# Gated layer with depthwise convolution and stick-breaking attention, normalised and projected

A Trainium2 kernel in Tile, and a series of changes to it. Each change is traced through the code, then its result is given.

The sequence is handled in four chunks of 512 tokens. For each chunk TensorE forms projections from high and low float32r parts, and the results feed a convolution branch, attention over the chunk itself and all earlier chunks, and an output projection with normalisation and residual. In `attention` each unit is one head and one key chunk: scores go to PSUM tiles of tag `T`, ScalarE applies a sigmoid, VectorE scans into a `pr` tile, `flip` transposes the four `pr` tiles of a unit into `ah` and `al`, and `gather` multiplies those with the values. Python generators are interleaved by `merge` on a cost model (`Clock`), which only chooses the order of issue; `when` defers work, and `room` runs deferred work that names the oldest tile of a tag before that tag is taken again. Tile supplies the semaphores and gives out slots at first write.

## The inputs

The reference program's inputs, by name, type and shape:

~~~text
x: float32 [1, 2048, 1024]
meta_tokens: float32 [16, 1024]
pre_norm_g: float32 [1, 1024]
post_norm_g: float32 [1, 1024]
w_in: float32 [1, 1024, 3584]
conv_w: float32 [1, 31, 512]
conv_b: float32 [1, 512]
conv_ln_g: float32 [1, 512]
conv_ln_b: float32 [1, 512]
w_pw2: float32 [1, 512, 512]
b_pw2: float32 [1, 512]
w_out: float32 [1, 1024, 1024]
~~~

## The kernel

This version passes the check below. Parts that the changes do not touch are left out, as marked.

~~~python
from collections import deque
from contextlib import ExitStack
import numpy as np
import concourse.bass as bass
import concourse.tile as tile
from concourse import mybir
from concourse._compat import with_exitstack
from concourse.masks import make_identity
F32 = mybir.dt.float32
F32R = mybir.dt.float32r
BF16 = mybir.dt.bfloat16
AF = mybir.ActivationFunctionType
ALU = mybir.AluOpType
PSUM = bass.MemoryType.PSUM
DRAM = bass.MemoryType.DRAM
P = 128
D = 1024
KD = D // P
SEQ = 2048
NM = 16
TC = 512
NCH = SEQ // TC
NTB = TC // P
CC = 512
NJ = CC // P
NH = 8
HD = 64
CW = 31
HIST = CW - 1
NPROJ = 3584
OC = 256
MS = NM + 1
SCALE = HD ** -0.5
EV, WB, RAWS, PR, EHL = 6, 4, 2, 9, 4
APART = (), (), (2, 3), (1, 2, 3)
LAGS, LEAD = 1.5, 0.2
TAP, APART_TAP = 0.67, 1.25
EARLY = 6
LAG = 3
WINDOW = 10.0
BANKS = {"mm": 2, "T": 4, "av": 1, "cv": 1}
G_A, G_B, G_CG, G_Q, G_K, G_V, G_SG = (4 * i for i in range(7))
def slab_keys():
    for g in range(NPROJ // P):
        for k in range(0, KD, 4):
            yield "w_in", g * P, P, k
    for j in range(NJ):
        yield "w_pw2", j * P, P, 0
    for n in range(0, D, OC):
        for k in range(0, KD, 2):
            yield "w_out", n, OC, k
SHARES = (29.8, 172.7), (73.1, 217.8), (116.0, 217.8), (160.4, 138.3)
def extent(ap):
    return ap.offset, ap.offset + sum((n - 1) * abs(d) for d, n in list(ap.ap)[1:])
class Clock:
    def __init__(self):
        self.ready, self.used, self.free, self.rings, self.bufs = {}, {}, {}, {}, {}
        self.dma = 0.0
        self.soon = []
    def writers(self, ap, before=None):
        return [e for e in self.soon if e.touches(e.outs, ap) and (not before or e.n < before)]
    def readers(self, ap):
        return [e for e in self.soon if e.touches(e.ins, ap)]
    def at(self, ap, before=None):
        late = self.writers(ap, before)
        if late:
            return max(e.at() for e in late) + 1.5
        parts = self.ready.get(ap.name)
        if not parts:
            return 0.0
        lo, hi = extent(ap)
        hit = [t for o, t in parts.items() if lo <= o <= hi]
        return max(hit or parts.values())
    def take(self, tag, bufs, name):
        ring = self.rings.setdefault(tag, deque())
        self.bufs[tag] = bufs
        if len(ring) == bufs:
            self.free[name] = self.used.get(ring.popleft(), 0.0)
        ring.append(name)
    def oldest(self, tag, bufs):
        ring = self.rings.get(tag, ())
        return ring[0] if len(ring) == bufs else None
    def next_free(self, tag, n=1):
        ring = self.rings.get(tag, ())
        late = [0.0]
        for name in list(ring)[: max(0, n - (self.bufs.get(tag, n) - len(ring)))]:
            late.append(self.used.get(name, 0.0))
            late += [e.at() + 1.5 for e in self.soon if name in e.names]
        return max(late)
class Later:
    count = 0
    def __init__(self, clock, what, ins, outs, engine, date, room):
        self.clock, self.what, self.ins, self.outs = clock, what, ins, outs
        self.engine, self.date, self.room = engine, date, room
# ... lines 95 to 108 left out
    def at(self):
        t = max([self.date] + [self.clock.at(a, self.n) for a in self.ins])
        if self.room:
            t = max(t, self.clock.next_free(self.room))
        return t
class Engine:
    def __init__(self, clock, engine, cost, wait, run):
        self.clock, self.engine, self.cost, self.wait, self.run = clock, engine, cost, wait, run
        self.now = self.work = 0.0
        self.gap = None
    def __getattr__(self, name):
        call = getattr(self.engine, name)
        def issue(out, *args, **kw):
# ... lines 122 to 130 left out
            near = [a for a in ins if a.space != DRAM]
            when = max([c.at(a) for a in near] + [c.free.get(out.name, 0.0)]) + self.wait
            if self.gap:
                self.gap(when)
# ... lines 135 to 150 left out
def pe_cost(name, n, kw):
    return max(4.5e-3 + n * 4.41e-4, 0.108 if n >= 64 else 0.06), 0.19
def dve_cost(name, n, kw):
    if "scan" in name:
        return 0.06 + 2.21e-3 * n, 0.085
    return (0.06 if name == "tensor_tensor" else 0.125) + 1.055e-3 * n, 0.085
def act_cost(name, n, kw):
    extra = sum(hasattr(kw.get(k), "ap") for k in ("scale", "bias")) * 0.08
    return 0.07 + 8.33e-4 * n + extra + (0.15 if "accum_out" in kw else 0.0), 0.1
def pool_cost(name, n, kw):
# ... lines 161 to 165 left out
def sp_cost(name, n, kw):
    return 0.42, 0.0
class Stream:
    def __init__(self, pieces, engine):
        self.pieces, self.engine, self.done = pieces, engine, 0.0
        self.need = next(pieces, None)
    def at(self):
        return self.need() if self.need else float("inf")
    def go(self):
        before = self.engine.work
        self.need = next(self.pieces, None)
        self.done += self.engine.work - before
@with_exitstack
def trunk(ctx: ExitStack, tc: tile.TileContext, x, meta, cpack, post_g, wpack, out):
    nc = tc.nc
    w_in, w_pw2, w_out = "w_in", "w_pw2", "w_out"
    clock = Clock()
    soon = clock.soon
    def run(e):
        if e in soon:
            soon.remove(e)
            e.what()
    def force(mark):
        for e in clock.writers(mark):
            run(e)
    def when(what, ins, outs=(), engine=None, date=0.0, tag=None):
        soon.append(Later(clock, what, ins, outs, engine, date, tag))
    pe = Engine(clock, nc.tensor, pe_cost, 0.15, run)
    dve = Engine(clock, nc.vector, dve_cost, 0.04, run)
    act = Engine(clock, nc.scalar, act_cost, 0.04, run)
    pool = Engine(clock, nc.gpsimd, pool_cost, 0.04, run)
    sp = Engine(clock, nc.sync, sp_cost, 0.0, run)
    def in_us(t, what, ins=(), outs=()):
        when(what, ins, outs, date=pe.now + t)
    slab_at = {key: wpack[i] for i, key in enumerate(slab_keys())}
    const = ctx.enter_context(tc.tile_pool(name="const", bufs=1))
    sb = ctx.enter_context(tc.tile_pool(name="sb", bufs=1))
    ps = ctx.enter_context(tc.tile_pool(name="ps", bufs=1, space=PSUM))
    dr = ctx.enter_context(tc.tile_pool(name="dr", bufs=1, space=DRAM))
    hold = set()
    def room(tag, bufs):
        while True:
            old = clock.oldest(tag, bufs)
            assert old not in hold, old
            late = [e for e in soon if old in e.names]
            if not late:
                return
            run(late[0])
    def T(tag, shape, bufs, dt=F32):
        room(tag, bufs)
        t = sb.tile(shape, dt, tag=tag, name=tag, bufs=bufs)
        clock.take(tag, bufs, t.name)
        return t
    def PT(tag, shape):
        bufs = BANKS[tag]
        room(tag, bufs)
        t = ps.tile(shape, F32, tag=tag, name=tag, bufs=bufs)
        clock.take(tag, bufs, t.name)
        return t
    def need(*aps, tag=None, given=None, evs=0):
        def at():
            if given and not given():
                return 1e6
            t = max([clock.at(a) for a in aps] + [0.0])
            if tag:
                t = max(t, clock.next_free(tag))
            if evs:
                t = max(t, clock.next_free("ev", evs) - 1.0)
            return t + 0.1
        return at
    ident = const.tile([P, P], F32, name="ident")
    make_identity(nc, ident)
    cp = const.tile([P, NJ * CW + KD + 4 * NJ], F32, name="cp")
    cw = cp[:, 0 : NJ * CW].rearrange("p (j w) -> p j w", w=CW)
    o = NJ * CW
    preg = cp[:, o : o + KD]
    o += KD
    convb = cp[:, o : o + NJ]
    lng = cp[:, o + NJ : o + 2 * NJ]
    lnb = cp[:, o + 2 * NJ : o + 3 * NJ]
    bpw = cp[:, o + 3 * NJ : o + 4 * NJ]
    nhalf = const.tile([P, 1], F32, name="nhalf")
    nc.gpsimd.memset(nhalf, -0.5)
    tri = const.tile([P, TC], F32, name="tri")
    nc.gpsimd.memset(tri, 0.0)
    one = nc.gpsimd.to_reg(1.0)
    nc.gpsimd.affine_select(
        tri[:, TC - P :], tri[:, TC - P :], pattern=[[-1, P]], compare_op=ALU.is_gt, fill=one,
        base=0, channel_multiplier=1,
    )
    vcol = [const.tile([P, NJ, NTB], F32, name=f"vcol{i}") for i in range(2)]
    zcol = const.tile([P, 1], F32, name="zcol")
    nc.gpsimd.memset(zcol, 0.0)
    vm = const.tile([P, 2, NJ, P], F32R, name="vm")
    km = const.tile([P, 2, NJ, 2 * NM], F32R, name="km")
    zt = const.tile([P, TC], F32, name="zt")
    cm = const.tile([P, NTB, NH, MS], F32, name="cm")
    sgm = const.tile([P, NTB, NH, MS], F32, name="sgm")
    ct = [const.tile([P, HIST + TC], F32, name=f"ct{j}") for j in range(NJ)]
    def clear():
        for j in range(NJ):
            nc.gpsimd.memset(ct[j][:, 0 : HIST - NM], 0.0)
        nc.gpsimd.memset(km.bitcast(F32), 0.0)
        nc.gpsimd.memset(vm.bitcast(F32), 0.0)
        nc.gpsimd.memset(cm, 0.0)
        nc.gpsimd.memset(sgm, 0.0)
    kscr = dr.tile([NH, 2, HD, NM + SEQ], F32, name="kscr")
    qscr = dr.tile([NJ, 2, P, NM + SEQ], F32, name="qscr")
    vscr = dr.tile([NJ, NM + SEQ, 2 * P], F32, name="vscr")
    sscr = dr.tile([NCH, NJ, P, TC], F32, name="sscr")
    gscr = dr.tile([NCH, NJ, P, TC], F32, name="gscr")
    u_now = []
    xs = {}
    taps, taps_apart = deque(), deque()
    def step():
        for e in list(soon):
            if e in soon and e.at() <= pe.now + LEAD and (
                e.engine is None or e.engine.now <= pe.now + LAGS
            ):
                run(e)
        while taps and dve.now + TAP <= pe.now + LAGS:
            tap()
        while taps_apart and pool.now + APART_TAP <= pe.now + LAGS:
            tap_apart()
    def tap():
        if next(taps[0], None) is None:
            taps.popleft()
    def tap_apart():
        if next(taps_apart[0], None) is None:
            taps_apart.popleft()
    def fill_gap(when):
        dve.gap = None
        while taps and dve.now + TAP <= when:
            tap()
        dve.gap = fill_gap
    dve.gap = fill_gap
    def rstd_of(acc, n, eps, rows=P, cols=1):
        v = T("st1", [P, cols], 4)
        pool.tensor_scalar(v[:rows], acc[:rows], 1.0 / n, eps, op0=ALU.mult, op1=ALU.add)
        r = T("st2", [P, cols], 8)
        pool.tensor_tensor(
            r[:rows], v[:rows], nhalf[:rows].to_broadcast([rows, cols]), op=ALU.pow
        )
        return r
    def ev():
        return T("ev", [P, 1 + NM + TC], EV)[:, : NM + TC]
    def sumsq(t, rows=P):
        junk = T("ev", [P, D], EV, BF16)
        acc = T("st0", [P, 1], 4)
        act.activation(junk[:rows], t, AF.Square, accum_out=acc[:rows])
        return acc
    def split(y, hi, lo, eng=pool, then=None):
        def high():
            act.activation(hi, y, AF.Copy)
            when(low, [hi, y], [lo])
        def low():
            eng.tensor_tensor(lo, y, hi.bitcast(F32), op=ALU.subtract)
            if then:
                then()
        when(high, [y], [hi, lo])
    def finish_off(pieces):
        while True:
            try:
                next(pieces)
# ... lines 330 to 332 left out
        def cols(g):
            for j in range(NJ):
                yield w_in, (g + j) * P, P, 0, KD
# ... lines 336 to 342 left out
        def out_specs(k0, k1):
            for n in range(0, D, OC):
                yield w_out, n, OC, k0, k1
# ... lines 346 to 363 left out
    wscr = dr.tile([len(again), P, 2, 4 * P], F32, name="wscr")
# ... lines 365 to 381 left out
    def load_raw():
        while todo_raw and len(raws) < RAWS:
# ... lines 384 to 387 left out
            raws.append([raw, 0])
    def prepare(most=WB):
        while most and todo_w:
            if tags.count("w") < WB:
                tag, bufs = "w", WB
            elif not (raws or todo_raw) and tags.count("wr") < RAWS:
                tag, bufs = "wr", RAWS
            else:
                return
            tags.append(tag)
            most -= 1
            key, n, kept, save = todo_w.popleft()
            both = T(tag, [P, 2, 4 * P], bufs, F32R)[:, :, :n]
            if kept:
                sp.dma_start(both.bitcast(F32), place[key][:, :, :n])
            else:
                if not raws:
                    load_raw()
                raw, i = raws[0]
                def keep_it(key=key, both=both):
                    when(
                        lambda: pool.dma_start(place[key], both.bitcast(F32)), [both[:, 1]]
                    )
                split(raw[:, i], both[:, 0], both[:, 1], then=keep_it if save else None)
                raws[0][1] += 1
                if i:
                    raws.popleft()
                    in_us(2.0, load_raw)
            ready.append(
                (key, [both[:, i].rearrange("p (k n) -> p k n", n=key[2]) for i in range(2)])
            )
    def release():
        held.pop()
        tags.popleft()
        prepare()
    def weights(w, n0, cols=P, ka=0, kb=KD):
        parts = []
        for k0 in range(ka, kb, 4 * P // cols):
            if not ready:
                prepare()
            key, both = ready.popleft()
            held.append(key)
            assert key == (w, n0, cols, k0)
            parts.append(both)
        return parts
    def mm3(w, mh, ml, nk, n, last=True, given=None):
        pt = None
        for k0 in range(0, nk, 2):
# ... lines 436 to 452 left out
    def segs(c, with_meta):
        if c == 0 and with_meta:
            h = (NM + TC) // 2
            return [(0, h), (h, h)]
        return [(NM, TC)]
    def new_u():
        u_now[:] = [T(n, [P, KD, NM + TC], 1, F32R) for n in ("uh", "ul")]
    def load_meta():
        m = T("q2", [P, D], 2)[:NM]
        sp.dma_start(m, meta)
        sp.dma_start(cp, cpack)
        return m
    def meta_norm(m):
        r = rstd_of(sumsq(m, NM), D, 1e-6, NM)
        dve.tensor_scalar(m, m, r[:NM], None, op0=ALU.mult)
    def meta_in(m):
        uh, ul = u_now
        yield need(m, tag="T")
        pt = PT("T", [P, KD, NM])
        for k in range(KD):
            pe.transpose(pt[:, k, :], m[:, k * P : (k + 1) * P], ident[:NM, :NM])
        t = ev()[:, : KD * NM].rearrange("p (k n) -> p k n", n=NM)
        dve.tensor_tensor(
            t, pt, preg.unsqueeze(2).to_broadcast([P, KD, NM]), op=ALU.mult
        )
        hi = uh[:, :, 0:NM]
        act.activation(hi, t, AF.Copy)
        dve.tensor_tensor(ul[:, :, 0:NM], t, hi.bitcast(F32), op=ALU.subtract)
        keep["meta"] = True
    def tok():
        return T("tok", [P, 2, D], 2)
    def load_in(c, half):
        t = tok()
        for b in range(2):
            t0 = c * TC + (2 * half + b) * P
            sp.dma_start(t[:, b], x[t0 : t0 + P, :])
            xs[c, 2 * half + b] = t[:, b]
        for b in range(2):
            norm_in(c, 2 * half + b)
    def norm_in(c, tb):
        t = xs[c, tb]
        def measure():
            acc = sumsq(t)
            when(lambda: rate(acc), [acc])
        def rate(acc):
            r = rstd_of(acc, D, 1e-6)
            when(lambda: scale(r), [r, t], [t])
        def scale(r):
            dve.tensor_scalar(t, t, r, None, op0=ALU.mult)
            keep["scaled", c, tb] = True
        when(measure, [t], tag="ev")
    def turn_in(c):
        if c:
            yield need(given=lambda: ("gates", c - 1) in keep)
            new_u()
        uh, ul = u_now
        keep["turned", c] = 0
        yield need(given=lambda: all(("scaled", c, tb) in keep for tb in range(NTB)))
        for k in range(KD):
            yield need(*(xs[c, tb] for tb in range(NTB)), tag="T")
            pt = PT("T", [P, TC])
            for tb in range(NTB):
                pe.transpose(
                    pt[:, tb * P : (tb + 1) * P], xs[c, tb][:, k * P : (k + 1) * P], ident
                )
            g = preg[:, k : k + 1]
            act.activation(uh[:, k, NM:], pt, AF.Copy, scale=g)
            dve.scalar_tensor_tensor(
                ul[:, k, NM:], pt, g, uh[:, k, NM:].bitcast(F32), op0=ALU.mult, op1=ALU.subtract
            )
            keep["turned", c] = k + 1
    def proj(c, g, evac, with_meta):
        yield need(given=lambda: ("turned", c) in keep and (c or "meta" in keep))
        w = weights(w_in, g * P)
        uh, ul = u_now
        for o, n in segs(c, with_meta):
            pt = yield from mm3(
                w, lambda k: uh[:, k, o : o + n], lambda k: ul[:, k, o : o + n], KD, n,
                o + n == NM + TC,
                (lambda k: k < keep["turned", c]) if keep["turned", c] < KD else None,
            )
            evac(pt, o, n)
    def qk_proj(c, g, scr, with_meta):
        for j in range(NJ):
            o0 = 0 if (with_meta and c == 0) else NM
            hilo = []
            def ev_qk(pt, o, n):
                if not hilo:
                    hilo.extend(T("ehl", [P, NM + TC], EHL, F32R) for _ in range(2))
                hi, lo = hilo
                act.activation(hi[:, o : o + n], pt, AF.Copy)
                dve.tensor_tensor(
                    lo[:, o : o + n], pt, hi[:, o : o + n].bitcast(F32), op=ALU.subtract
                )
            yield from proj(c, g + j, ev_qk, with_meta)
            hi, lo = hilo
            def store(j=j, hi=hi, lo=lo):
# ... lines 550 to 575 left out
    def in_proj(c):
        base = HIST - NM
        for j in range(NJ):
            sgb = []
            def ev_b(pt, o, n):
                if not sgb:
                    sgb.append(T("ehl", [P, NM + TC], EHL))
                act.activation(sgb[0][:, o : o + n], pt, AF.Sigmoid)
            def ev_a(pt, o, n):
                if c > 0:
                    dve.tensor_copy(ct[j][:, 0:HIST], ct[j][:, TC : TC + HIST])
                dve.tensor_tensor(
                    ct[j][:, base + o : base + o + n], pt, sgb[0][:, o : o + n], op=ALU.mult
                )
            yield from proj(c, G_B + j, ev_b, True)
            yield from proj(c, G_A + j, ev_a, True)
            if j in APART[c]:
                taps_apart.append(conv_apart(c, j))
            else:
                taps.append(conv(c, j))
        yield from qk_proj(c, G_K, kscr, True)
        yield from values(c)
        yield from qk_proj(c, G_Q, qscr, False)
    def values(c):
        for j in range(NJ):
# ... lines 601 to 613 left out
            def differences(vt, j):
# ... lines 615 to 621 left out
                if c == 0:
                    when(lambda: turn(dv, j, NM, 0, 1), [dv], ["v"], tag="T")
            def turn(dv, j, rows, t0, nb):
                pt = PT("T", [P, NTB, P])[:rows, :nb]
                for b in range(nb):
# ... lines 627 to 667 left out
    def sb_gate(c):
        for j in range(NJ):
            def ev_g(pt, o, n):
                sg = ev()[:, :TC]
                act.activation(sg, pt, AF.Sigmoid)
                dve.tensor_tensor(sg, pt, sg, op=ALU.mult)
                when(lambda j=j: sp.dma_start(gscr[c, j], sg), [sg], ["g"])
            yield from proj(c, G_SG + j, ev_g, False)
# ... lines 676 to 690 left out
    def conv_apart(c, j):
        acc = T("acc", [P, TC], 4)
        def product(w):
            pd = T("pd", [P, TC], 2)
            act.activation(pd, ct[j][:, w : w + TC], AF.Copy, scale=cw[:, j, w : w + 1])
            return pd
# ... lines 697 to 704 left out
        accs[c][j] = acc
    def conv_norm(c, accs, sw, xh):
        scaled = []
        def summed():
            if len(accs) == NJ:
                return pe.now
            return max(dve.now, pool.now, pe.now) + 2.0 if taps or taps_apart else 1e6
        yield summed
        while taps:
            tap()
        while taps_apart:
            tap_apart()
        def scale(tb, mv):
            r = rstd_of(mv[:, 1:2], 1, 1e-5)
            def times():
                dve.tensor_scalar(xh[tb], xh[tb], r, None, op0=ALU.mult)
                scaled.append(tb)
            when(times, [xh[tb], r], [xh[tb]])
        for tb in range(NTB):
            yield need(*(accs[j][:, tb * P : (tb + 1) * P] for j in range(NJ)), tag="T")
            pt = PT("T", [P, CC])
            for j in range(NJ):
                pe.transpose(
                    pt[:, j * P : (j + 1) * P], accs[j][:, tb * P : (tb + 1) * P], ident
                )
            st = T("bst", [P, 6], 3)
            dve.bn_stats(st, pt)
            mv = T("bmv", [P, 2], 5)
            dve.bn_aggr(mv, st)
            dve.tensor_scalar(xh[tb], pt, mv[:, 0:1], None, op0=ALU.subtract)
            when(lambda tb=tb, mv=mv: scale(tb, mv), [mv])
        yield need(given=lambda: len(scaled) == NTB)
        for j in range(NJ):
            yield need(*xh, tag="T", evs=1)
            pt = PT("T", [P, TC])
            for tb in range(NTB):
                pe.transpose(
                    pt[:, tb * P : (tb + 1) * P], xh[tb][:, j * P : (j + 1) * P], ident
                )
            g, b = lng[:, j : j + 1], lnb[:, j : j + 1]
            sg, y = ev()[:, :TC], accs[j]
            act.activation(sg, pt, AF.Sigmoid, scale=g, bias=b)
            act.activation(y, pt, AF.Identity, scale=g, bias=b)
            hi = T("mixs", [P, TC], 8, F32R)
            lo = T("mixs", [P, TC], 8, F32R)
            def swish(y, sg, hi, lo):
                dve.tensor_tensor(y, y, sg, op=ALU.mult)
                split(y, hi, lo)
            when(lambda a=(y, sg, hi, lo): swish(*a), [y, sg], [hi, lo])
            sw.append((hi, lo))
    def conv_gate(c, gates):
        for j in range(NJ):
            def ev_g(pt, o, n):
                act.activation(gates[j], pt, AF.Sigmoid)
                dve.tensor_tensor(gates[j], pt, gates[j], op=ALU.mult)
            yield from proj(c, G_CG + j, ev_g, False)
        keep["gates", c] = True
    def conv_out(c, sw, gates, mixc):
        yield need(given=lambda: len(sw) == NJ)
        for j in range(NJ):
            w = weights(w_pw2, j * P, P, 0, NJ)
            pt = yield from mm3(w, lambda k: sw[k][0], lambda k: sw[k][1], NJ, TC)
            y = gates[j] if j < NJ - 1 else ev()[:, :TC]
            dve.scalar_tensor_tensor(
                y, pt, bpw[:, j : j + 1], gates[j], op0=ALU.add, op1=ALU.mult
            )
            hi = T("mixc", [P, TC], 8, F32R)
            lo = T("mixc", [P, TC], 8, F32R)
            split(y, hi, lo)
            mixc.append((hi, lo))
        keep["conv", c] = True
    def load_q(c, h):
        force("q")
        q2 = T("q2", [P, 2, TC], 2, F32R)
        rows = slice(h % 2 * HD, (h % 2 + 1) * HD)
        for half in range(2):
            sp.dma_start(
                q2[half * HD : (half + 1) * HD].bitcast(F32),
                qscr[h // 2, :, rows, NM + c * TC : NM + (c + 1) * TC].rearrange("i p s -> p i s"),
            )
        return dict(q2=q2, prev=[None] * NTB)
    def load_k(h, kc):
        force("k")
        s0 = NM + kc * TC
        kk = T("kk", [P, TC], 2, F32R)
        sp.dma_start(
            kk.bitcast(F32), kscr[h, :, :, s0 : s0 + TC].rearrange("l d s -> (l d) s")
        )
        return kk
    def load_first(c, force=False):
        if ("first", c) not in keep and (force or (("q", c) in keep and ("z", c - 1) in keep)):
            keep["first", c] = load_q(c, 0), load_k(0, c)
    def attention(c, mixs):
        heads = {}
        def load_v(h, kc):
            if kc == c:
                force("v")
            s0, e = NM + kc * TC, h % 2
            vk = T("vk", [P, NTB, P], 2, F32R)
            sp.dma_start(
                vk.bitcast(F32),
                vscr[h // 2, s0 : s0 + TC, e * P : (e + 1) * P].rearrange(
                    "(b p) d -> p b d", p=P
                ),
            )
            return vk
        def weigh(u, r):
            h, kc, diag, kk = u["h"], u["kc"], u["diag"], u["kk"]
            hd = heads[h]
            prev = hd["prev"]
            wd = P * (r + 1) if diag else TC
            wz = max(wd, 256)
            z = PT("T", [P, TC])
            for i in range(2):
                pe.matmul(
                    z[:, :wz], hd["q2"][:, i, r * P : (r + 1) * P], kk[:, :wz],
                    start=(i == 0), stop=(i == 1),
                )
            act.activation(z[:, :wd], z[:, :wd], AF.Sigmoid, scale=-SCALE)
            pr = T("pr", [P, TC], PR)
            dve.tensor_tensor_scan(
                pr[:, :wd][:, ::-1], z[:, :wd][:, ::-1],
                tri[:, TC - wd :][:, ::-1] if diag else zcol.to_broadcast([P, TC]),
                1.0 if diag else prev[r][:, 0:1],
                op0=ALU.mult, op1=ALU.max,
            )
            prev[r] = pr
            u["a"].append(pr)
            if kc == 0:
                when(
                    lambda: pool.tensor_copy(cm[:, r, h, NM : NM + 1], pr[:, 0:1]), [pr], [cm]
                )
        def flip(u, b):
            r0 = b if u["diag"] else 0
            pt = PT("T", [P, TC])
            for r in range(r0, NTB):
                pe.transpose(
                    pt[:, r * P : (r + 1) * P], u["a"][r][:, b * P : (b + 1) * P], ident
                )
            ah = T("ah", [P, TC], 3, F32R)
            act.activation(ah[:, r0 * P :], pt[:, r0 * P :], AF.Copy)
            al = T("al", [P, TC], 3, F32R)
            dve.tensor_tensor(
                al[:, r0 * P :], pt[:, r0 * P :], ah[:, r0 * P :].bitcast(F32), op=ALU.subtract
            )
            u["at"].append((ah, al))
        def gather(u, b):
            r0 = b if u["diag"] else 0
            ah, al = u["at"][b]
            if u["diag"] and b == 0:
                heads[u["h"]]["av"] = PT("av", [P, TC])
            av = heads[u["h"]]["av"]
            first = u["diag"] and b == 0
            last = u["kc"] == 0 and b == NTB - 1
            v = u["vk"][:, b, :]
            pe.matmul(av[:, r0 * P :], v, ah[:, r0 * P :], start=first, stop=False)
            pe.matmul(av[:, r0 * P :], v, al[:, r0 * P :], start=False, stop=last)
            if last:
                finish(u["h"])
        def needs_of(u, b):
            first = u["diag"] and b == 0
            late = c == NCH - 1 and u["h"] >= EARLY and u["kc"] == 0 and b == NTB - 1
            return need(
                *u["at"][b], u["vk"], tag="av" if first else None,
                evs=2 if u["kc"] == 0 and b == NTB - 1 and not late else 0,
                given=(lambda: "s" in keep) if late else None,
            )
        def finish(h):
# ... lines 873 to 881 left out
            else:
# ... lines 883 to 885 left out
                def total():
                    pool.tensor_tensor(tmp, tmp, oth, op=ALU.add)
                    pool.dma_start(sscr[c, h // 2, m : m + HD], tmp)
                    keep["total", c, h] = True
                when(total, [tmp, oth], [tmp, "s"])
            del heads[h]
        order = [(h, kc) for h in range(NH) for kc in range(c, -1, -1)]
        load_first(c, True)
        heads[0], kk = keep["first", c]
        done = None
        flips = deque()
        pend = []
        fin = None
        for i in range(len(order) + 1):
            u = None
            if i < len(order):
                h, kc = order[i]
                u = dict(h=h, kc=kc, diag=kc == c, kk=kk, a=[], at=[])
                if i + 1 < len(order):
                    if order[i + 1][0] != h:
                        heads[h + 1] = load_q(c, h + 1)
                    kk = load_k(*order[i + 1])
            for b in range(NTB if u else len(flips)):
                if b == 1 and not u and c == NCH - 1:
                    fin = meta_keys(c, EARLY, NH, mixs)
                    next(fin)
                if u:
                    yield need(heads[u["h"]]["q2"], u["kk"], tag="T")
                    weigh(u, b)
                if len(pend) >= LAG:
                    yield needs_of(*pend[0])
                    gather(*pend.pop(0))
                if u and b == NTB - 1:
                    u["vk"] = load_v(u["h"], u["kc"])
                if flips and (b or not u or flips[0][0] is not done):
                    f = flips.popleft()
                    yield need(*f[0]["a"], tag="T")
                    flip(*f)
                    pend.append(f)
            if u:
                flips.extend((u, b) for b in range(NTB))
            if i == len(order) - 1:
                keep["z", c] = True
                load_first(c + 1)
            if i == 1:
                force(zt)
                yield need(zt, tag="T")
                pt = PT("T", [P, NTB, NH, NM])
                for r in range(NTB):
                    pe.transpose(
                        pt[:, r].rearrange("p h s -> p (h s)"), zt[:, r * P : (r + 1) * P], ident
                    )
                dve.tensor_copy(sgm[:, :, :, 0:NM], pt)
                pool.memset(sgm[:, :, :, NM:], 0.0)
                if c == 0:
                    in_us(15.0, meta_v, outs=[vm])
            done = u
        for p in pend:
            yield needs_of(*p)
            gather(*p)
        if fin:
            yield from fin
    def meta_keys(c, h0, h1, mixs):
        hs = slice(h0, h1)
# ... lines 950 to 971 left out
        def bring(j):
            sp.dma_start(given[j][1], sscr[c, j])
            sp.dma_start(given[j][0], gscr[c, j])
            when(lambda: rest(j), [given[j][1], vcol[c % 2]], [given[j][1]])
# ... lines 976 to 981 left out
        def fetch(j):
            given[j] = [ev()[:, :TC] for _ in range(2)]
            hold.update(t.name for t in given[j])
            bring(j)
# ... lines 986 to 1011 left out
        for j in js:
# ... lines 1013 to 1027 left out
            mixs.append((hi, lo))
    def out_products(w, mix, ks, half, whole=True):
        bank = None
        for i, k in enumerate(ks):
# ... lines 1032 to 1063 left out
    def out_last(y, mh, ml):
        def products(o, tb, wh, wl, start, stop):
            h, l = (t[:, tb * P : (tb + 1) * P] for t in (mh, ml))
            pe.matmul(o, h, wh, start=start, stop=False)
            pe.matmul(o, h, wl, start=False, stop=False)
            pe.matmul(o, l, wh, start=False, stop=stop)
        def square(src, acc):
            junk = T("ev", [P, TC], EV, BF16)[:, : src.shape[1]]
            act.activation(junk, src, AF.Square, accum_out=acc)
# ... lines 1073 to 1120 left out
    def out_proj(c, mixc, mixs):
# ... lines 1122 to 1125 left out
        for qn in range(D // OC):
            w = weights(w_out, qn * OC, OC)
            cols = slice(qn * OC, (qn + 1) * OC)
            for i in range(2):
# ... lines 1130 to 1140 left out
                when(
                    lambda t=t, pg=pg: pool.tensor_tensor(
                        t, t, pg.to_broadcast([P, 2, OC]), op=ALU.mult
                    ),
                    [t, pg], [t],
                )
        pieces = [(i, tb) for tb in range(NTB) for i in range(2)]
        rates = []
        def place(n):
            i, tb = pieces[n]
            return y[tb // 2][:, tb % 2, i * 512 : i * 512 + 512]
        def fetch(n):
            i, tb = pieces[n]
            t = ev()[:, :512]
            t0 = c * TC + tb * P
            sp.dma_start(t, x[t0 : t0 + P, i * 512 : i * 512 + 512])
            when(lambda: add(n, t), [t, rates[0], place(n)], [place(n)], engine=dve)
        def rate():
            ss = T("ss", [P, NTB], 2)
            dve.tensor_reduce(ss, sq, axis=mybir.AxisListType.X, op=ALU.add)
            rates.append(rstd_of(ss, D, 1e-6, P, NTB))
            fetch(0)
            fetch(1)
        def add(n, t):
            i, tb = pieces[n]
            o = place(n)
            dve.scalar_tensor_tensor(
                o, o, rates[0][:, tb : tb + 1], t, op0=ALU.mult, op1=ALU.add
            )
            t0 = c * TC + tb * P
            when(
                lambda: pool.dma_start(out[t0 : t0 + P, i * 512 : i * 512 + 512], o), [o]
            )
            if n + 2 < len(pieces):
                fetch(n + 2)
            if n in (3, 7) and c + 2 < NCH:
                when(lambda: load_in(c + 2, n // 4), [], tag="tok")
        when(rate, [sq])
    def chain(*gens):
        for g in gens:
            yield from g
    def either(first, second):
        a, b = Stream(first, pe), Stream(second, pe)
        while a.need or b.need:
            yield lambda: min(a.at(), b.at())
            (b if b.at() <= max(pe.now, a.at()) else a).go()
    def move():
        if taps:
            tap()
# ... lines 1190 to 1193 left out
    def merge(main, fill, extra, main_us, fill_us):
        main, fill, extra = (Stream(s, pe) for s in (main, fill, extra))
        while main.need or fill.need or extra.need:
            step()
            m, f, e = main.at(), fill.at(), extra.at()
            ahead = fill.done - main.done * fill_us / main_us
            if e <= pe.now:
                s = extra
            elif m <= pe.now and f <= pe.now:
                s = fill if ahead < 0 else main
            elif m <= pe.now and ahead > -WINDOW:
                s = main
            elif f <= pe.now and ahead < WINDOW:
                s = fill
            else:
                s = min((main, fill, extra), key=lambda s: s.at())
                if s.at() > 1e5:
                    move()
                    continue
            s.go()
        return main.done, fill.done, extra.done
    accs = [{} for _ in range(NCH)]
    mixc = [[] for _ in range(NCH)]
    mixs = [[] for _ in range(NCH)]
    def tail(c):
        force("v")
        room_of = [T("mixc", [P, TC], 8) for _ in range(2 * NJ)]
        sw, xh, gates = [], [room_of[i] for i in (0, 1, 3, 5)], [room_of[i] for i in (2, 4, 6, 7)]
        if c == 0:
            for half in range(2):
                load_in(1, half)
        one = [conv_gate(c, gates), conv_out(c, sw, gates, mixc[c])]
        two = [conv_norm(c, accs[c], sw, xh)]
        if c + 1 < NCH:
            one.append(in_proj(c + 1))
            two.append(turn_in(c + 1))
        yield from either(chain(*one), chain(*two))
    def later_part(c):
        parts.append([tok() for _ in range(2)])
        for i in range(D // TC):
            hi, lo = (T("acc", [P, TC], 4, F32R) for _ in range(2))
            raw = ev()[:, :TC]
            for n in range(i * TC, (i + 1) * TC, OC):
                sp.dma_start(
                    raw[:, n - i * TC : n - i * TC + OC], slab_at[w_out, n, OC, KD - 2][:, OC:]
                )
            keep["w", i] = hi, lo
            split(raw, hi, lo)
        a, b = (T(n, [P, KD, NM + TC], 1)[:, :, :TC] for n in ("uh", "ul"))
        keep["s"], keep["gate"] = a[:, 0], a[:, 1]
        force("g")
        sp.dma_start(a[:, 1], gscr[c, NJ - 1])
        keep["pg"] = a[:, 2:4]
        sp.dma_start(
            a[:, 2:4], post_g.rearrange("o (i n) -> o i n", n=TC).to_broadcast([P, 2, TC])
        )
        keep["x"] = b
        for tb in range(NTB):
            t0 = c * TC + tb * P
            in_us(
                8.0 + 6 * tb,
                lambda tb=tb, t0=t0: sp.dma_start(
                    b[:, 2 * tb : 2 * tb + 2],
                    x[t0 : t0 + P].rearrange("p (i n) -> p i n", n=TC),
                ),
                outs=[b],
            )
        yield from out_part(parts[0], c)
    with tc.manual_schedule(
        engines={e.engine for e in (nc.tensor, nc.vector, nc.scalar, nc.gpsimd, nc.sync)}
    ):
        new_u()
        load_in(0, 0)
        load_in(0, 1)
        m = load_meta()
        load_raw()
        clear()
        while len(soon):
            run(soon[0])
        meta_norm(m)
        prepare()
        spent = [merge(iter(()), either(in_proj(0), either(turn_in(0), meta_in(m))), iter(()), 1, 1)]
        for c in range(NCH):
            fill, extra = [sb_gate(c)], iter(())
            if c > 0:
                fill.append(out_proj(c - 1, mixc[c - 1], mixs[c - 1]))
                extra = meta_keys(c - 1, 0, NH, mixs[c - 1])
            fill.append(tail(c))
            if c + 1 == NCH:
                fill.append(later_part(c))
                extra = chain(extra, meta_keys(c, 0, EARLY, mixs[c]))
            spent.append(
                merge(attention(c, mixs[c]), chain(*fill), extra, *SHARES[c])
            )
        while soon:
            run(soon[0])
        out_last(parts[0], *mixs[-1][-1])
def kernel(**inputs):
    import concourse.bacc as _bacc
    from concourse.bass_utils import run_bass_kernel_spmd as _run
    f = {n: np.asarray(a) for n, a in inputs.items()}
    cols = lambda a: a.reshape(-1, P).T
    cw = f["conv_w"][0].T.reshape(NJ, P, CW).transpose(1, 0, 2).reshape(P, NJ * CW)
    arrays = {
        "x": np.ascontiguousarray(f["x"][0]),
        "meta": np.ascontiguousarray(f["meta_tokens"]),
        "cpack": np.ascontiguousarray(
            np.concatenate(
                [cw, cols(f["pre_norm_g"])]
                + [cols(f[n]) for n in ("conv_b", "conv_ln_g", "conv_ln_b", "b_pw2")],
                axis=1,
            )
        ),
        "post_g": np.ascontiguousarray(f["post_norm_g"]),
        "wpack": np.stack(
            [
                f[w][0][k * P : k * P + 4 * P * P // cols, n : n + cols]
                .reshape(-1, P, cols).transpose(1, 0, 2).reshape(P, 4 * P)
                for w, n, cols, k in slab_keys()
            ]
        ),
    }
    nc = _bacc.Bacc("TRN2", target_bir_lowering=False, num_devices=1)
    aps = {
        n: nc.dram_tensor(n, a.shape, F32, kind="ExternalInput").ap() for n, a in arrays.items()
    }
    out = nc.dram_tensor("out", (SEQ, D), F32, kind="ExternalOutput").ap()
    with tile.TileContext(nc) as tc:
        trunk(tc, out=out, **aps)
    res = _run(nc, [arrays], core_ids=[0])
    return res.results[0]["out"].reshape(1, SEQ, D)
~~~

## The check

Each version is built for the chip and then run in the instruction-level simulator with its race detector on. The run must end, and the outputs must be finite and agree with the reference within bounds. A version can fail by a data race (a PSUM bank conflict among them), a semaphore race, a deadlock, NaN or inf, wrong values, a read of memory that it has not written, or a refusal by the build. The simulator fills memory that was never written with NaN and refuses most reads of bytes that still belong to an earlier tile. Tile gives a tile its slot at its first write; tiles of one tag take their slots in the order in which the code first writes them, while other ready work may be reordered; a deadlock over slots is found when the kernel is built.

## Change 1, to the kernel above

This one passes the check and is taken as given; a later change starts from it.

~~~diff
--- before.py
+++ after.py
@@ -31,7 +31,7 @@
 OC = 256
 MS = NM + 1
 SCALE = HD ** -0.5
-EV, WB, RAWS, PR, EHL = 6, 4, 2, 9, 4
+EV, WB, RAWS, PR, EHL = 5, 4, 2, 8, 4
 APART = (), (), (2, 3), (1, 2, 3)
 LAGS, LEAD = 1.5, 0.2
 TAP, APART_TAP = 0.67, 1.25
@@ -222,7 +222,7 @@
         t = ps.tile(shape, F32, tag=tag, name=tag, bufs=bufs)
         clock.take(tag, bufs, t.name)
         return t
-    def need(*aps, tag=None, given=None, evs=0):
+    def need(*aps, tag=None, n=1, given=None, evs=0):
         def at():
             if given and not given():
                 return 1e6
@@ -786,10 +786,11 @@
     def load_k(h, kc):
         force("k")
         s0 = NM + kc * TC
-        kk = T("kk", [P, TC], 2, F32R)
+        kk = T("kk", [P, 2, TC], 2, F32R)
         sp.dma_start(
-            kk.bitcast(F32), kscr[h, :, :, s0 : s0 + TC].rearrange("l d s -> (l d) s")
+            kk[:, 0].bitcast(F32), kscr[h, :, :, s0 : s0 + TC].rearrange("l d s -> (l d) s")
         )
+        sp.dma_start(kk[HD:, 1].bitcast(F32), kscr[h, 0, :, s0 : s0 + TC])
         return kk
     def load_first(c, force=False):
         if ("first", c) not in keep and (force or (("q", c) in keep and ("z", c - 1) in keep)):
@@ -808,18 +809,29 @@
                 ),
             )
             return vk
-        def weigh(u, r):
-            h, kc, diag, kk = u["h"], u["kc"], u["diag"], u["kk"]
-            hd = heads[h]
-            prev = hd["prev"]
-            wd = P * (r + 1) if diag else TC
-            wz = max(wd, 256)
-            z = PT("T", [P, TC])
-            for i in range(2):
+        def scores(u, r0):
+            q2, kk = heads[u["h"]]["q2"], u["kk"]
+            out = []
+            for r in (r0, r0 + 1):
+                wd = P * (r + 1) if u["diag"] else TC
+                wz = max(wd, 256)
+                z = PT("T", [P, TC])
                 pe.matmul(
-                    z[:, :wz], hd["q2"][:, i, r * P : (r + 1) * P], kk[:, :wz],
-                    start=(i == 0), stop=(i == 1),
-                )
+                    z[:, :wz], q2[:, 0, r * P : (r + 1) * P], kk[:, 0, :wz],
+                    start=True, stop=False,
+                )
+                out.append((z, wd, wz))
+            for e, (z, wd, wz) in enumerate(out):
+                rows, r = slice(e * HD, (e + 1) * HD), r0 + e
+                pe.matmul(
+                    z[:, :wz], q2[rows, 1, r * P : (r + 1) * P], kk[rows, e, :wz],
+                    start=False, stop=True,
+                )
+            for e, (z, wd, wz) in enumerate(out):
+                weigh(u, r0 + e, z, wd)
+        def weigh(u, r, z, wd):
+            h, kc, diag = u["h"], u["kc"], u["diag"]
+            prev = heads[h]["prev"]
             act.activation(z[:, :wd], z[:, :wd], AF.Sigmoid, scale=-SCALE)
             pr = T("pr", [P, TC], PR)
             dve.tensor_tensor_scan(
@@ -909,9 +921,6 @@
                 if b == 1 and not u and c == NCH - 1:
                     fin = meta_keys(c, EARLY, NH, mixs)
                     next(fin)
-                if u:
-                    yield need(heads[u["h"]]["q2"], u["kk"], tag="T")
-                    weigh(u, b)
                 if len(pend) >= LAG:
                     yield needs_of(*pend[0])
                     gather(*pend.pop(0))
@@ -922,6 +931,9 @@
                     yield need(*f[0]["a"], tag="T")
                     flip(*f)
                     pend.append(f)
+                if u and b % 2 == 0:
+                    yield need(heads[u["h"]]["q2"], u["kk"], tag="T", n=2)
+                    scores(u, b)
             if u:
                 flips.extend((u, b) for b in range(NTB))
             if i == len(order) - 1:
~~~

## Change 2, on top of change 1

~~~diff
--- before.py
+++ after.py
@@ -228,7 +228,7 @@
                 return 1e6
             t = max([clock.at(a) for a in aps] + [0.0])
             if tag:
-                t = max(t, clock.next_free(tag))
+                t = max(t, clock.next_free(tag, n))
             if evs:
                 t = max(t, clock.next_free("ev", evs) - 1.0)
             return t + 0.1
~~~

The change passes the argument `n` of `need` on to `clock.next_free`, so that a wait can ask for more than one free tile of a tag. Two things are to be checked: whether `next_free("T", 2)` returns a finite time covering both banks `scores` takes, and whether the issue order that `merge` then picks leaves every slot's last reader ahead of the write that reuses it.

`need` defaults to `n=1`, and only the call before `scores` passes 2. With a full ring of four, `n - (self.bufs.get(tag, n) - len(ring))` is 2, so the loop takes the two oldest names, the very two that the next two `take` calls pop. Each adds a recorded use time, and `e.at() + 1.5` of any deferred entry that names it. Inside `need` the value 1e6 comes only from `given`, which this call does not set, so the date is finite and covers both banks.

That date reaches only `Stream.at`, hence the choice of `merge` among streams; the order inside `attention` stands. There `gather` pops one of at most three `pend` entries before `flip` adds one, so three `ah` and `al` slots hold the tiles of `attention` itself. The older unit's last `flip` precedes `scores(u, 0)`, so `pr` needs 4 + 4 = 8. In `scores`, `flip`, `conv_norm` and `turn_in` no yield separates `PT("T", ...)` from the reads of that bank, so another stream starts with those reads issued. Deferred readers of any tag are run by `room` before `T` or `PT` takes the slot.

Verdict: it passes the check.

Result: the version passed the check.

## Change 3, on top of change 2

~~~diff
--- before.py
+++ after.py
@@ -921,6 +921,10 @@
                 if b == 1 and not u and c == NCH - 1:
                     fin = meta_keys(c, EARLY, NH, mixs)
                     next(fin)
+                if u:
+                    if b % 2 == 0:
+                        yield need(heads[u["h"]]["q2"], u["kk"], tag="T", n=2)
+                        scores(u, b)
                 if len(pend) >= LAG:
                     yield needs_of(*pend[0])
                     gather(*pend.pop(0))
~~~

The change adds, ahead of the `gather` step in the loop of `attention`, a block that waits for two `T` banks and calls `scores` on even `b`. Two things are to be checked: whether `scores` runs exactly once per row pair, so that `u["a"][r]` and `prev[r]` belong to row block `r`, and whether the eight `pr` slots are released by `flip` before `scores` needs them.

On even `b`, `scores` now stands twice: in the added block, and after `flip` in the version it starts from, which the diff keeps. Each call appends two tiles to `u["a"]`, so a unit takes 8 `pr`, and `u["a"][2]` and `[3]` are row blocks 0 and 1 again. `flip` would transpose wrong rows, a wrong value; but slots are settled at build, before any value exists.

In chunk 0 at b = 2, `done["a"][1]` to `[3]`, `u["a"][0]` to `[3]` and `u["a"][4]` fill all eight slots; the next scan waits for a `cm` copy or `flip(done, 1)`, both issued later.

No order gets past chunk 1, unit (0, 0). Even with flips 0 and 1 of `done` through, `done["a"][2]` and `[3]` await flip 2, `done["a"][6]` and `[7]` are `prev[2]` and `prev[3]`, and `u["a"][0]` to `[3]` await u's flips: eight. The scan into `u["a"][4]` needs a ninth. The four `z` of the two calls at b = 2 each need one of the 4 `T` banks until their scans, and `flip(done, 2)` needs a bank after them. Scan waits for flip, flip for scan.

Verdict: it deadlocks.

Result: the version deadlocked.

~~~text
DeadlockException: Deadlock detected!
Tile pr_3435 (needed by I-3436, InstTensorScalarPtr from kernel.py::149) is waiting for a slot of tag 'pr' (without tag= or offset=, a tile's tag is its name) of pool 'sb' (bufs=8); all of that tag's slots are held by pr_2926, pr_2990, pr_2993, pr_3264, pr_3267, pr_3345, pr_3348, pr_3432.
If the tiles on a line above must be live at the same time, raise bufs= for their tag or give some of them another tag.
  line 1337, in kernel: with tile.TileContext(nc) as tc:
~~~

## Change 4, to the kernel above

~~~diff
--- before.py
+++ after.py
@@ -1163,18 +1163,18 @@
             fetch(1)
         def add(n, t):
             i, tb = pieces[n]
-            o = place(n)
+            rs = rates[0]
+            cols = slice(i * 512, i * 512 + 512)
             dve.scalar_tensor_tensor(
-                o, o, rates[0][:, tb : tb + 1], t, op0=ALU.mult, op1=ALU.add
+                t, y[tb // 2][:, tb % 2, cols], rs[:, tb : tb + 1], t,
+                op0=ALU.mult, op1=ALU.add,
             )
             t0 = c * TC + tb * P
-            when(
-                lambda: pool.dma_start(out[t0 : t0 + P, i * 512 : i * 512 + 512], o), [o]
-            )
+            when(lambda: pool.dma_start(out[t0 : t0 + P, cols], t), [t])
             if n + 2 < len(pieces):
                 fetch(n + 2)
             if n in (3, 7) and c + 2 < NCH:
-                when(lambda: load_in(c + 2, n // 4), [], tag="tok")
+                load_in(c + 2, n // 4)
         when(rate, [sq])
     def chain(*gens):
         for g in gens:
@@ -1218,7 +1218,7 @@
     def tail(c):
         force("v")
         room_of = [T("mixc", [P, TC], 8) for _ in range(2 * NJ)]
-        sw, xh, gates = [], [room_of[i] for i in (0, 1, 3, 5)], [room_of[i] for i in (2, 4, 6, 7)]
+        sw, gates, xh = [], room_of[::2], room_of[1::2]
         if c == 0:
             for half in range(2):
                 load_in(1, half)
~~~

The change makes `add` write its result into the fetched `ev` tile and store from there, calls `load_in` directly, and deals `room_of` alternately to `gates` and `xh`. Two things are to be checked: whether all reads of `y` are issued before `load_in` takes its `tok` slot, and whether each `mixc` slot that `hi` and `lo` take in `conv_out` is released without waiting on their own `split`.

Pieces 0 to 3 read `y[0]`, 4 to 7 read `y[1]`. `add(3)` issues its own `dve.scalar_tensor_tensor` before it calls `load_in`, whose `tok()` passes through `room`. That loop runs every deferred entry naming the oldest tile; each pending `add` lists `place(n)`, and one created by a `fetch` on the way is found on the next pass. `add(7)` exists only through `add(5)` and `add(3)`, so `y[0]` is replaced first and `y[1]` second, after all reads. The store now reads `t`, listed in its `when`, so `room` guards that `ev` slot too.

`mixc` has eight slots, four under `gates` and four under `xh`. `conv_out` waits for `len(sw) == NJ`, by when every transpose reading `xh` is issued: four slots come free. Through step j, `hi` and `lo` need 2(j + 1). For j = 0, 1, 2 that is 2, 4, 6 against 4, 5, 6 from `xh` and the gates of earlier splits, never `gates[j]` itself. `room`, which now names `gates[j]` and `xh[j]` at step j, does not force those splits; `step` walks `soon` in entry order, where they stand first. At j = 3 `y` is an `ev` tile, so `gates[3]` is free after `dve.scalar_tensor_tensor`: 8 against 8. Tile takes any free slot at first write, so alternate dealing changes no count.

Verdict: it passes the check.

Result: the version passed the check.
